# A change to a kernel

A Trainium2 kernel in raw Bass. Each change is traced through the code before it is run; then its result is given, and at the end why.

## The inputs

From the reference program:

~~~python
D_MODEL = 1024
BATCH = 1
SEQ = 1024
DEPTH = 1
HEAD_DIM = 64
DIL_GROUPS = ((128, 1), (512, 4), (2048, 16))
N_DIL_GROUPS = 3
A_HEADS_PER_GROUP = 4
A_HEADS = N_DIL_GROUPS * A_HEADS_PER_GROUP
A_WIDTH = A_HEADS * HEAD_DIM
A_OUT = A_HEADS_PER_GROUP * HEAD_DIM
SB_HEADS = 8
SB_WIDTH = SB_HEADS * HEAD_DIM
BLOCK = 128
ROPE_THETA = 10000.0
MEM_LEN = 256
X_HEADS = 4
X_HEAD_DIM = 128
X_WIDTH = X_HEADS * X_HEAD_DIM
D_FF = ((8 * D_MODEL // 3 + 127) // 128) * 128
CONV_WIDTH = 3
EPS = 1e-6
IN_COLS = 3 * A_WIDTH + 3 * SB_WIDTH + 2 * D_MODEL
CHUNK = 64
N_META = 16
Q_BLOCK = 128
NEG_INF = -1e30
ROPE_BASE = 10000.0
FOX_HEADS = 8
FOX_HEAD_DIM = D_MODEL // (2 * FOX_HEADS)
FOX_WIDTH = FOX_HEADS * FOX_HEAD_DIM
MLA_HEADS = 8
MLA_NOPE_DIM = 64
MLA_ROPE_DIM = 32
MLA_V_DIM = D_MODEL // (2 * MLA_HEADS)
MLA_Q_RANK = D_MODEL // 4
MLA_KV_RANK = D_MODEL // 8
MLA_QK_DIM = MLA_NOPE_DIM + MLA_ROPE_DIM
MLA_WIDTH = MLA_HEADS * MLA_V_DIM
D_IN = sum(IN_SPLITS)
def setup_inputs(seed=0):
    out = dict(first_inputs(seed))
    for name, value in second_inputs(seed + 1).items():
        if name != "x":
            out[name + "_2"] = value
    return out
def setup_inputs(seed=0):
    import zlib
    import numpy as np
    out = dict(_drawn_inputs(seed))
    spreads = {}
    factors = {'ln_mix_g': 3.94,
     'b_gate': 8.0,
     'ln_x_g': 8.0,
     'ln_mem_g': 8.0,
     'q_norm_2': 6.078,
     'kv_norm_2': 3.896,
     'ln_ffn_g': 5.76,
     'conv_b': 6.079}
    for name, (base, spread) in spreads.items():
        noise = np.random.default_rng([zlib.crc32(name.encode()), seed]).standard_normal(out[name].shape)
        drawn = base * np.exp(spread * noise) if base else spread * noise
        out[name] = __import__('jax').numpy.asarray(drawn.astype(out[name].dtype))
    for name, factor in factors.items():
        out[name] = (out[name] * factor).astype(out[name].dtype)
    return out
~~~

## The kernel

This version passes the check below. Parts that the changes do not touch are left out, as marked.

~~~python
from contextlib import ExitStack
import concourse.bass as bass
from concourse import mybir
F32 = mybir.dt.float32
F32R = mybir.dt.float32r
BF16 = mybir.dt.bfloat16
ACT = mybir.ActivationFunctionType
ALU = mybir.AluOpType
AX_X = mybir.AxisListType.X
P = 128
D = 1024
C = D // P
T = 1024
NT = T // P
HALF = 512
MEM = 256
META = 16
HD = 64
A_GROUPS = 3
A_DIL = (1, 4, 16)
# ... lines 21 to 35 left out
class Stage:
# ... lines 37 to 48 left out
    def slot(self, k):
        return (self.j0 + k) % 2
    def jobs_before(self, i, k):
        return (self.j0 + k) // 2 + i * (len(self.jobs) // 2)
    def done(self, i, k):
        kind = self.jobs[k]
# ... lines 55 to 127 left out
        for what in riders:
# ... lines 129 to 133 left out
    for what in first[0]:
        emit(*what)
    for what in first[1][:4]:
# ... lines 137 to 139 left out
    for what in rest[:3]:
# ... lines 141 to 155 left out
def x_order():
# ... lines 157 to 165 left out
    for h in range(2):
        for x, (half, j) in enumerate([(hf, j) for hf in range(2) for j in range(2)]):
# ... lines 168 to 176 left out
    return out
def program(nc, a, out):
    st_load = Stage(None, 1, ["x"] * 11, 0, 0)
# ... lines 180 to 186 stand in the diff
    st_sb = Stage(st_a[1], 2, list("wwwxo") * 2, 48, 6)
    st_g0 = Stage(st_sb, 1, list("wwxw"), 0, 3)
    st_g = Stage(st_g0, 7, list("w") + list("xxxxxxxw") + list("wxw"), 0, 4)
    st_g1 = Stage(st_g, 1, list("xxxxxxxw"), 0, 1)
    st_nx = Stage(st_g1, 1, ["o", "x"], 0, 0)
    X_JOBS = list("wwoooo") + list("xxxw") * 2
# ... lines 193 to 195 left out
    st_f0 = Stage(st_nf, 1, list("wwww"), 0, 4)
    st_ffn = Stage(st_f0, D_FF // 256 - 1, list("w") + list("xxxw") * 2 + list("www"), 0, 6)
    st_f1 = Stage(st_ffn, 1, list("xxxw") * 2, 0, 2)
# ... lines 199 to 203 left out
    st_fox = Stage(st_log, 2, list("wwwxoo") * 2, 116, 6)
    st_lat = Stage(st_fox, 1, list("wwww"), 2, 4)
# ... lines 206 to 208 left out
    st_mla = Stage(st_nkvm, 2, list("xwxwxoo") * 2, 116, 4)
# ... lines 210 to 214 left out
    scratch_c = nc.dram_tensor("decay_rows", (2, 8, T + META), F32, kind="Internal").ap()
    scratch_h = nc.dram_tensor("residual_spill", (P, C * T), F32, kind="Internal").ap()
    with ExitStack() as ctx:
        def sem(name):
            return ctx.enter_context(nc.semaphore(name))
# ... lines 220 to 222 left out
        hT = sb("hT", [P, C, T])
# ... lines 224 to 229 left out
        ident, ones = consts[:, 0, :], consts[:, 1, :]
# ... lines 231 to 258 left out
        with ExitStack() as s:
            qA = [[sb(f"qA{g}_{h}", [P, T], F32, s) for h in range(2 if g < 2 else 0)] for g in range(A_GROUPS)]
            kA = [sb(f"kA{g}", [P, T], F32, s) for g in range(A_GROUPS)]
            vA = [sb(f"vA{g}", [P, NT, MW], F32, s) for g in range(A_GROUPS)]
            pA = [sb(f"pA{n}", [P, HALF], F32, s) for n in range(3)]
            mA = [sb(f"mA{h}", [P, 24], F32, s) for h in range(2)]
            mtA = [sb(f"mtA{h}", [24, P], F32, s) for h in range(2)]
            cos_a = sb("cos_a", [P, T], F32, s)
# ... lines 267 to 273 stand in the diff
        with ExitStack() as s:
            sQ = [sb(f"sb_query_high{h}", [P, T], F32R, s) for h in range(2)]
            sK = [sb(f"sb_key_parts{h}", [P, T], F32R, s) for h in range(2)]
# ... lines 277 to 350 left out
        lat = nc.alloc_sbuf_tensor_at("latents", [P, 3, T + META], F32, offset=q_at)
        qMh = [over_h(f"qM_high{h}", [P, T]) for h in range(2)]
        qMl = [over_h(f"qM_low{h}", [P, T]) for h in range(2)]
# ... lines 354 to 359 stand in the diff
        w_landed = [sem(f"w_landed{n}") for n in range(2)]
        w_high = sem("w_high_ready")
        w_ready = sem("w_ready")
        tile_done = sem("tile_done")
        job_done = sem("job_done")
        job_free = [sem(f"job_free{n}") for n in range(2)]
        unit_done = sem("unit_done")
        unit_free = [sem(f"unit_free{n}") for n in range(4)]
        n_sq, sq_used, n_std, n_rs, n_tmp, n_hi, n_lo = (
            sem(x) for x in ("n_square", "n_square_used", "n_std", "n_rstd", "n_scaled", "n_high", "n_low"))
        spilled = sem("residual_spilled")
        a_q, a_row, a_pv, a_dve, a_y = (
            sem(x) for x in ("a_qk_ready", "a_shift_ready", "a_prob_used", "a_dve_step", "a_y_ready"))
        y_high, y_low, reloaded, g_t, g_h, g_m = (
            sem(x) for x in ("y_high_ready", "y_low_ready", "residual_reloaded", "mix_ready", "mix_high_ready",
                             "mix_low_ready"))
        w_part = sem("w_part_landed")
        x_neg, x_turned, x_pv, x_o, x_oh, x_ol = (
            sem(x) for x in ("x_minus_max_ready", "x_maxT_ready", "x_prob_used", "x_out_ready", "x_out_high_ready", "x_out_low_ready"))
        x_rows = [sem(f"x_rows_landed{h}") for h in range(2)]
        f_c, f_c1, f_act, f_prod, f_hi, f_lo = (
            sem(x) for x in ("conv_started", "conv_tap1", "silu_done", "act_ready", "act_high_ready",
                             "act_low_ready"))
        l_dve, l_act, l_cs, l_hl, l_spill = (
            sem(x) for x in ("decay_dve_step", "decay_act_step", "decay_scanned", "decay_split", "decay_spilled"))
        k_set, kx_in = sem("second_block_set"), [sem(f"key_rows_landed{h}") for h in range(2)]
        p_neg, p_turned, p_pv, p_den, p_u, p_dve, p_o, p_v = (
            sem(x) for x in ("p_minus_max_ready", "p_maxT_ready", "p_prob_used", "p_denominator_ready",
                             "p_numerator_ready", "p_dve_step", "p_out_ready", "p_v_ready"))
        p_exp, p_lo, p_vh, p_vm = (
            sem(x) for x in ("p_exp_done", "p_low_ready", "p_v_high_ready", "p_meta_v_high_ready"))
        f_qh, f_kh, f_kl, f_qk = (
            sem(x) for x in ("f_q_high_ready", "f_k_high_ready", "f_k_low_ready", "f_qk_parts_ready"))
        p_rows = [sem(f"p_rows_landed{h}") for h in range(2)]
        rope2_in, q_nope, k_nope, r_dve, q_rot, q_rh, m_qk = (
            sem(x) for x in ("rope2_landed", "q_nope_ready", "k_nope_ready", "rope_dve_step", "q_rope_ready",
# ... lines 396 to 401 stand in the diff
            sem(x) for x in ("sb_minus_abs", "sb_exp", "sb_log", "sb_softplus_ready", "sb_sums_done",
                             "sb_carry_ready", "sb_weights_used", "sb_carry_zeroed"))
        s_hi, s_lo, s_qh, s_kh, s_set = (
            sem(x) for x in ("sb_soft_high_ready", "sb_soft_low_ready", "sb_query_high_ready", "sb_key_high_ready",
                             "sb_constants_set"))
        masks_cast = sem("masks_cast")
        def wait_done(eng, st, i, k):
            w, v = st.done(i, k)
            eng.wait_ge(tile_done if w else job_done, v)
        def wait_pair(eng, st, i, k):
            eng.wait_ge(job_free[st.slot(k)], st.jobs_before(i, k))
        def wait_freed(eng, st, i, k):
            eng.wait_ge(job_free[st.slot(k)], st.jobs_before(i, k) + 1)
# ... lines 415 to 420 left out
        hv = hT[:, :, :]
# ... lines 422 to 449 left out
        def norm_act(act, name):
            st, src, width, _, d, dst, sq_, nrm_ = NORMS[name]
            call, base, split = NORM[name]
            cs, nt, rows = src.shape[1], max(width // P, 1), min(width, P)
# ... lines 454 to 469 left out
            nc.scalar.activation(std[0:rows, 0:nt], pair[st.slot(0)][0:rows, 0:2 * nt:2], ACT.Sqrt,
                                 scale=1.0 / d, bias=eps[0:rows, :]).then_inc(n_std, 1)
            act.wait_ge(n_std, call + 1)
            nc.scalar.sem_inc(job_free[st.slot(0)], 1)
            if not isinstance(dst, str):
                for c in range(cs):
                    act.wait_ge(n_tmp, base + c + 1)
                    nc.scalar.activation(dst[0][:, c, :], nrm_[c % 2][:, 0:width], ACT.Copy).then_inc(n_hi, 1)
        def norm_pe(pe, name):
            st, src, width, _, d, dst, sq_, nrm_ = NORMS[name]
            call, base, split = NORM[name]
            cs, nt, rows = src.shape[1], max(width // P, 1), min(width, P)
# ... lines 482 to 495 left out
            mm.then_inc(job_done, 1)
        def norm_dve(dve, name):
            st, src, width, g_, d, dst, sq_, nrm_ = NORMS[name]
            call, base, split = NORM[name]
            cs, nt, rows = src.shape[1], max(width // P, 1), min(width, P)
            wait_freed(dve, st, 0, 0)
            nc.vector.reciprocal(rstd[0:rows, 0:nt], std[0:rows, 0:nt]).then_inc(n_rs, 1)
            wait_done(dve, st, 0, 1)
            R = pair[st.slot(1)][:, 0:width]
            def low(c):
                dve.wait_ge(n_hi, split + c + 1)
                nc.vector.tensor_tensor(dst[1][:, c, :], nrm_[c % 2][:, 0:width],
                                        dst[0][:, c, :].bitcast(F32), ALU.subtract).then_inc(n_lo, 1)
            def add(c):
# ... lines 510 to 513 left out
            for c in range(cs):
# ... lines 515 to 520 left out
                to = src[:, c, :] if dst == "keep" else nrm_[c % 2][:, 0:width]
# ... lines 522 to 588 left out
        XS, NM, KV, NX, SB = st_load, st_nmem, st_kv, st_nmix, st_sb
# ... lines 590 to 733 left out
        def _(pool):
            def split(slot, n):
# ... lines 736 to 738 left out
                nc.gpsimd.tensor_tensor(WL[slot][:, :], w_raw[slot][:, :], WH[slot][:, :].bitcast(F32),
                                        ALU.subtract).then_inc(w_ready, 1)
# ... lines 741 to 774 left out
        def _(act):
            for k in range(11):
                wait_done(act, XS, 0, k)
                src = pair[XS.slot(k)]
                if k < 8:
                    dst = hT[:, :, k * P:(k + 1) * P]
# ... lines 781 to 784 left out
                nc.scalar.activation(dst, src.rearrange("p (c n) -> p c n", c=C), ACT.Copy).then_inc(job_free[XS.slot(k)], 1)
            act.wait_ge(c_ready, 1)
            for k in range(11):
                act.wait_ge(job_free[XS.slot(k)], XS.jobs_before(0, k) + 1)
            norm_act(act, "mem")
            with act.Fori(0, KV.iters) as i:
                wait_done(act, KV, i, 0)
                act.nop(nofuse=True)
                nc.scalar.activation(xkT[:, i, :], pair[KV.slot(0)][:, 0:MEM], ACT.Copy).then_inc(job_free[KV.slot(0)], 1)
                wait_done(act, KV, i, 1)
                act.nop(nofuse=True)
                nc.scalar.activation(xv[:, :, bass.ds(i * P, P)],
                                     pair[KV.slot(1)][:, 0:MEM].rearrange("p (t n) -> p t n", t=2),
                                     ACT.Copy).then_inc(job_free[KV.slot(1)], 1)
            norm_act(act, "mix")
            nc.scalar.preload_act_table_set("natural_log_exp_and_others")
# ... lines 801 to 809 stand in the diff
                n = -1
                for what in a_order():
                    if what[0] == "mt":
                        h = what[1]
# ... lines 814 to 820 stand in the diff
                    if what[0] != "p2":
                        continue
                    _, h, g, u, unit = what
# ... lines 824 to 831 left out
            act.wait_ge(a_y, 2)
            with act.Fori(0, SB.iters) as i:
                for q in range(2):
# ... lines 835 to 837 left out
                    for h in range(2):
                        for o in (0, HD):
                            nc.scalar.activation(sQ[h][o:o + HD, :], pair[SB.slot(J)][HD * h:HD * h + HD, :],
                                                 ACT.Copy, scale=HD ** -0.5).then_inc(s_qh, 1)
                    wait_done(act, SB, i, J + 1)
                    for h in range(2):
                        nc.scalar.activation(sK[h][0:HD, :], pair[SB.slot(J + 1)][HD * h:HD * h + HD, :], ACT.Copy)\
                            .then_inc(s_kh, 1)
                    nc.scalar.activation(sKH[:, :], pair[SB.slot(J + 1)], ACT.Copy).then_inc(s_kh, 1)
                    wait_done(act, SB, i, J + 2)
                    nc.scalar.activation(vtS[:, :], pair[SB.slot(J + 2)], ACT.Copy).then_inc(job_free[SB.slot(J + 2)], 1)
# ... lines 849 to 878 left out
                    nc.scalar.activation(yT[:, i * 2 + (2 + q), :], pair[SB.slot(J + 4)], ACT.Copy)\
                        .then_inc(job_free[SB.slot(J + 4)], 1)
# ... lines 881 to 884 left out
            for c in range(6):
                nc.scalar.activation(YH[:, c, :], yT[:, c, :], ACT.Copy).then_inc(y_high, 1)
            act.wait_ge(y_high, 6)
            act.wait_ge(y_low, 6)
            act.dma_start(hT[:, :, :].rearrange("p a b -> p (a b)"), scratch_h).then_inc(reloaded, 16)
            def gates(st, i, k, n, x):
# ... lines 891 to 893 left out
                nc.scalar.activation(sg[x][:, :], pair[st.slot(k)], ACT.Sigmoid,
                                     bias=vecs[:, bass.ds(n + (V_BGATE + x * C), 1)]).then_inc(job_free[st.slot(k)], 1)
            def mix_high(n):
                act.wait_ge(g_t, n + 1)
                nc.scalar.activation(mixH[:, 0, :], sg[0][:, :], ACT.Copy).then_inc(g_h, 1)
# ... lines 899 to 906 left out
            for p in range(2):
                X = st_x[p]
                for h in range(2):
                    wait_done(act, X, 0, h)
                    nc.scalar.activation(qX[h][:, :], pair[X.slot(h)], ACT.Copy).then_inc(job_free[X.slot(h)], 1)
# ... lines 912 to 981 left out
            def attend_act(st, i, q, pb, scale, k_u):
# ... lines 983 to 990 left out
                for what in PO:
                    if what[0] == "p2":
# ... lines 993 to 995 left out
                        rows = META if j < 0 else P
# ... lines 997 to 1007 left out
            with act.Fori(0, FOX.iters) as i:
                for q in range(2):
                    J, pb, U = 6 * q, i * 2 + q, 58 * q
                    wait_done(act, FOX, i, J)
                    for h in range(2):
                        for o in (0, HD):
                            nc.scalar.activation(QS[h][o:o + HD, :], pair[FOX.slot(J)][HD * h:HD * h + HD, :],
                                                 ACT.Copy, scale=HD ** -0.5).then_inc(f_qh, 1)
                    wait_done(act, FOX, i, J + 1)
                    wait_unit(act, FOX, i, U)
                    for h in range(2):
                        rows = slice(HD * h, HD * h + HD)
                        for src, cs in ((bank[FOX.bank(U)][rows, 0:META], slice(T, T + META)),
                                        (pair[FOX.slot(J + 1)][rows, :], slice(0, T))):
                            nc.scalar.activation(KS[h][0:HD, cs], src, ACT.Copy).then_inc(f_kh, 1)
                    wait_done(act, FOX, i, J + 2)
                    act.wait_ge(p_o, pb + 1)
                    nc.scalar.activation(vtF[:, :], pair[FOX.slot(J + 2)], ACT.Copy)\
                        .then_inc(job_free[FOX.slot(J + 2)], 1)
# ... lines 1027 to 1030 left out
            nc.scalar.activation(lat[:, 2, 0:T], pair[LAT.slot(1)], ACT.Copy).then_inc(job_free[LAT.slot(1)], 1)
# ... lines 1032 to 1034 left out
            for x in range(2):
                wait_done(act, LAT, 0, 2 + x)
                nc.scalar.activation(lat[:, x, 0:T], pair[LAT.slot(2 + x)], ACT.Copy).then_inc(job_free[LAT.slot(2 + x)], 1)
# ... lines 1038 to 1044 left out
            with act.Fori(0, MLA.iters) as i:
                for q in range(2):
                    J, pm = 7 * q, i * 2 + q
                    pb = i * 2 + (q + 4)
                    for h in range(2):
                        k = J + 2 * h
                        wait_done(act, MLA, i, k)
                        nc.scalar.activation(qMh[h][0:HD, :], pair[MLA.slot(k)][0:HD, :], ACT.Copy).then_inc(q_nope, 1)
# ... lines 1053 to 1059 left out
                        nc.scalar.activation(qMh[h][HD:96, :], dF[HD:96, :], ACT.Copy).then_inc(q_rh, 1)
# ... lines 1061 to 1063 left out
            act.dma_start(hT[:, :, :].rearrange("p a b -> p (a b)"), scratch_h).then_inc(reloaded, 16)
            act.wait_ge(p_o, 8)
            for c in range(C):
                if c == C - 1:
                    act.wait_ge(p_o, 9)
                nc.scalar.activation(NH[:, c, 0:T], oT[:, c, :], ACT.Copy).then_inc(o_high, 1)
            act.wait_ge(o_low, C)
            with act.Fori(0, OUT.iters) as i:
                for x in range(2):
                    wait_done(act, OUT, i, x)
                    act.nop(nofuse=True)
                    nc.scalar.activation(yF[:, bass.ds(i * 2 + x, 1), :].rearrange("p a b -> p (a b)"),
                                         pair[OUT.slot(x)], ACT.Copy).then_inc(job_free[OUT.slot(x)], 1)
# ... lines 1077 to 1079 left out
            for t in range(NT):
# ... lines 1081 to 1083 left out
                nc.scalar.activation(oc(4 + t % 2), pair[st_st.slot(t)], ACT.Copy).then_inc(out_ready, 1)
                act.wait_ge(out_ready, t + 1)
                nc.scalar.sem_inc(job_free[st_st.slot(t)], 1)
        @block.vector
        def _(dve):
# ... lines 1089 to 1097 left out
            for free in (s_abs, s_e, s_l, s_sp, s_tri, s_acc, s_pv, s_hi, s_lo):
                nc.vector.sem_inc(free, 4)
            for free, n in ((g_m, 1), (f_lo, 2), (p_pv, 4), (p_lo, 2), (p_o, 1)):
                nc.vector.sem_inc(free, n)
# ... lines 1102 to 1104 left out
            def link(ins):
                step[0] += 1
                ins.then_inc(a_dve, 1)
                dve.wait_ge(a_dve, step[0])
            dve.wait_ge(tile_done, KV.w0 + KV.iters * KV.tiles)
            for g in range(A_GROUPS):
                link(nc.vector.memset(vA[g][:, :, HD:P], 1.0))
            dve.wait_ge(spilled, 16)
            for g in range(A_GROUPS):
# ... lines 1114 to 1140 stand in the diff
                m = mA[h]
                if g == 2:
                    r = nc.vector.tensor_reduce(m[:, 16 + 4 * u:20 + 4 * u], b.rearrange("p (n c) -> p n c", n=4),
                                                AX_X, ALU.max)
# ... lines 1145 to 1152 left out
            def turned(A, p, h, unit):
                wait_unit(dve, A, 0, unit)
                nc.vector.tensor_scalar(mtA[h][:, :], bank[A.bank(unit)][0:24, 0:P], -1.0, None, ALU.mult)\
                    .then_inc(unit_free[A.bank(unit)], 1)
            def row(A, p, h):
                dve.wait_ge(a_rows[h], 48 * (p + 1))
                r0, r1, r2 = mrows
                link(nc.vector.tensor_tensor(r0.rearrange("o (a r) -> o r a", r=4), r0.rearrange("o (a r) -> o r a", r=4),
                                             r1.rearrange("o (r a) -> o r a", r=4), ALU.min))
                link(nc.vector.tensor_tensor(r0.rearrange("o (a r) -> o r a", r=16), r0.rearrange("o (a r) -> o r a", r=16),
                                             r2.rearrange("o (r a) -> o r a", r=16), ALU.min))
                link(nc.vector.tensor_copy(shift[h][HD:HD + 1, :], r0))
                nc.vector.tensor_tensor(shift[h][0:1, :], r0, shift[h][HD:HD + 1, :].bitcast(F32), ALU.subtract)\
                    .then_inc(a_row, 1)
            def gather(A, k, h, g):
                dil = A_DIL[g]
                u0, d0 = (0, HD) if h == 0 else (HD, 0)
                x = pair[A.slot(k)]
                for dst, s_ in ((acc_u[u0:u0 + HD, :], u0), (acc_d[u0:u0 + HD, :], d0)):
                    src = x[s_:s_ + HD, :]
                    if g == 0:
                        r = nc.vector.tensor_copy(dst, src)
                    else:
                        dst = dst.rearrange("p (a r) -> p r a", r=dil)
                        r = nc.vector.tensor_tensor(dst, src.rearrange("p (r a) -> p r a", r=dil), dst, ALU.add)
                link(r)
                nc.vector.sem_inc(job_free[A.slot(k)], 1)
            q_dst = lambda g: [(qA[g][h], slice(HD * h, HD * h + HD)) for h in range(2)]
# ... lines 1181 to 1208 stand in the diff
                nc.vector.sem_inc(a_y, 1)
            def soft_low(n0, n):
                c0 = sb_first(n)
# ... lines 1212 to 1216 left out
                nc.vector.tensor_tensor(spL[n % 3][:, c0:HALF], xS[n % 4][:, c0:HALF],
                                        spH[n % 3][:, c0:HALF].bitcast(F32), ALU.subtract).then_inc(s_lo, 1)
            def carry(n0, n):
# ... lines 1220 to 1223 left out
                if j:
                    acc = accS[chain][:, c0:HALF]
                    nc.vector.tensor_tensor(acc, acc, xS[n % 4][:, c0:HALF], ALU.add).then_inc(s_acc, 1)
                else:
                    nc.vector.sem_inc(s_acc, 1)
            link(nc.vector.memset(sQL[0][HD:P, :].bitcast(F32), 0.0))
            link(nc.vector.memset(sQL[1][0:HD, :].bitcast(F32), 0.0))
            link(nc.vector.tensor_copy(triR[:, :], neg_tri))
            nc.vector.sem_inc(s_set, 1)
            with dve.Fori(0, SB.iters) as i:
                for q in range(2):
# ... lines 1235 to 1237 left out
                    for h in range(2):
                        rows = slice(HD * h, HD * h + HD)
                        r = nc.vector.scalar_tensor_tensor(sQL[h][rows, :], pair[SB.slot(J)][rows, :], HD ** -0.5,
                                                           sQ[h][rows, :].bitcast(F32), ALU.mult, ALU.subtract)
                    r.then_inc(job_free[SB.slot(J)], 1)
# ... lines 1243 to 1246 left out
                    r.then_inc(job_free[SB.slot(J + 1)], 1)
# ... lines 1248 to 1254 left out
                    nc.vector.tensor_copy(vS[:, :, :].rearrange("p a b -> p (a b)"), pair[SB.slot(J + 3)])\
                        .then_inc(job_free[SB.slot(J + 3)], 1)
                    for n in range(24 + 1):
                        if n >= 1:
# ... lines 1259 to 1262 left out
                            nc.vector.scalar_tensor_tensor(x, bank[SB.bank(U + m)][:, c0:HALF], 0.0, x,
                                                           ALU.max, ALU.add).then_inc(s_sp, 1)
# ... lines 1265 to 1275 left out
            def mix(st, i, k, freed, n):
                for x in range(2):
                    wait_done(dve, st, i, k + x)
                    wait_freed(dve, st, i, freed[x])
                    nc.vector.tensor_tensor(sg[x][:, :], sg[x][:, :], pair[st.slot(k + x)], ALU.mult)\
                        .then_inc(job_free[st.slot(k + x)], 1)
                for x in range(2):
                    wait_freed(dve, st, i, k + x)
                nc.vector.tensor_tensor(sg[0][:, :], sg[0][:, :], sg[1][:, :], ALU.add).then_inc(g_t, 1)
# ... lines 1285 to 1297 left out
            for p in range(2):
                X = st_x[p]
                def output(h):
# ... lines 1301 to 1305 left out
                    nc.vector.reciprocal(dX[:, :], pair[X.slot(ku + 1)]).then_inc(job_free[X.slot(ku + 1)], 1)
                    wait_freed(dve, X, 0, ku + 1)
                    nc.vector.tensor_tensor(uX[:, :], pair[X.slot(ku)], dX[:, :], ALU.mult).then_inc(x_o, 1)
                    dve.wait_ge(x_o, 2 * p + h + 1)
                    nc.vector.sem_inc(job_free[X.slot(ku)], 1)
# ... lines 1311 to 1419 left out
            def attend_dve(st, i, q, pb, out_chunk):
# ... lines 1421 to 1427 left out
                for what in PO:
# ... lines 1429 to 1437 left out
                    elif what[0] == "lo":
# ... lines 1439 to 1441 left out
                        rows = META if j < 0 else P
# ... lines 1443 to 1486 left out
            with dve.Fori(0, FOX.iters) as i:
                for q in range(2):
# ... lines 1489 to 1497 left out
                    for h in range(2):
                        rows = slice(HD * h, HD * h + HD)
# ... lines 1500 to 1517 left out
            for src, wait_, lo, n in ((bank[LAT.bank(0)], wait_unit, T, META), (pair[LAT.slot(0)], wait_done, 0, T)):
                wait_(dve, LAT, 0, 0)
                nc.vector.tensor_tensor(uF[R0:R1, 0:n], src[R0:R1, 0:n], rope_m[R0:R1, lo:lo + n], ALU.mult)
                nc.vector.tensor_tensor(dF[R0:R1, 0:n], src[R1:R2, 0:n], rope_m[R1:R2, lo:lo + n], ALU.mult)\
                    .then_inc(unit_free[LAT.bank(0)] if n == META else job_free[LAT.slot(0)], 1)
# ... lines 1523 to 1526 left out
                nc.vector.tensor_tensor(uF[R0:R1, 0:n], uF[R0:R1, 0:n], dF[R0:R1, 0:n], ALU.add).then_inc(l_dve, 1)
# ... lines 1528 to 1540 left out
            nc.vector.sem_inc(q_rot, 1)
# ... lines 1542 to 1550 left out
            with dve.Fori(0, MLA.iters) as i:
                for q in range(2):
                    J, pm, U = 7 * q, i * 2 + q, 58 * q
                    pb = i * 2 + (q + 4)
                    for h in range(2):
# ... lines 1556 to 1567 left out
                        nc.vector.tensor_tensor(qMl[h][0:HD, :], src[0:HD, :], qMh[h][0:HD, :].bitcast(F32), ALU.subtract)\
                            .then_inc(job_free[MLA.slot(k)], 1)
# ... lines 1570 to 1572 left out
                        nc.vector.tensor_tensor(kMl[h][0:HD, 0:T], src[0:HD, :], kMh[h][0:HD, 0:T].bitcast(F32),
                                                ALU.subtract).then_inc(job_free[MLA.slot(k + 1)], 1)
                        dve.wait_ge(q_rh, n + 1)
                        nc.vector.tensor_tensor(qMl[h][R0:R1, :], rt1[R0:R1, :], qMh[h][R0:R1, :].bitcast(F32),
                                                ALU.subtract).then_inc(m_qk, 1)
# ... lines 1578 to 1598 left out
        def _(pe):
            pe.wait_ge(c_landed, 16 * 4)
            pe.wait_ge(c_ready, 1)
            for k in range(11):
# ... lines 1603 to 1605 left out
                for c in range(C):
                    t_ = nc.tensor.transpose(pair[XS.slot(k)][:, c * r:(c + 1) * r], x_in[k % 4][0:r, c * P:(c + 1) * P],
                                             ident[0:r, 0:r])
                t_.then_inc(job_done, 1)
            norm_pe(pe, "mem")
            with pe.Fori(0, KV.iters) as i:
# ... lines 1612 to 1614 left out
                s_ = (KV.w0 + 1) % 2
                for t in range(2):
                    for c in range(C):
                        o = pair[KV.slot(1)][:, t * P:(t + 1) * P]
                        xh, xl = MH[:, c, t * P:(t + 1) * P], ML[:, c, t * P:(t + 1) * P]
                        nc.tensor.matmul(o, xh, WH[s_][:, c * P:(c + 1) * P], start=(c == 0), stop=False)
                        nc.tensor.matmul(o, xl, WH[s_][:, c * P:(c + 1) * P], start=False, stop=False)
                        mm = nc.tensor.matmul(o, xh, WL[s_][:, c * P:(c + 1) * P], start=False, stop=(c == C - 1))
                mm.then_inc(tile_done, 1)
            norm_pe(pe, "mix")
            for p in range(2):
# ... lines 1626 to 1640 stand in the diff
                        pe.wait_ge(a_q, 6 * p + 2 * g + 2)
                        wait_bank(pe, A, 0, unit)
                        b = bank[A.bank(unit)]
                        per = 4 if g == 2 else 2
                        for x in range(per):
# ... lines 1646 to 1649 left out
                            elif t % (NT // A_DIL[g]) == 0:
                                o, ks, mk = b[:, x * 256 + P:x * 256 + 256], t * P, m_own
                            else:
                                o, ks, mk = b[:, x * 256:x * 256 + 256], (t - 1) * P, m_band
                            nc.tensor.matmul(o, q_, kA[g][:, ks:(t + 1) * P], start=True, stop=False)
# ... lines 1655 to 1661 stand in the diff
                        wait_bank(pe, A, 0, unit)
                        nc.tensor.transpose(bank[A.bank(unit)][0:24, 0:P], mA[h][:, :], ident).then_inc(unit_done, 1)
                    elif what[0] == "p2":
                        _, h, g, u, unit = what
# ... lines 1666 to 1669 left out
                        for x in range(per):
# ... lines 1671 to 1675 left out
                            else:
                                lt = NT // A_DIL[g]
                                n = P if t % lt == lt - 1 else 2 * P
                                o, mk = b[:, x * 256:x * 256 + n], m_bandT[:, 0:n]
                                sh = shift[h][:, :].rearrange("k (a r) -> k r a", r=A_DIL[g])[
                                    :, t // lt, (t % lt) * P:(t % lt) * P + n]
                            nc.tensor.matmul(o, k_, qA[g][h][:, t * P:t * P + n], start=True, stop=False)
                            nc.tensor.matmul(o, identb, mk, start=False, stop=False)
                            mm = nc.tensor.matmul(o.rearrange("p (r a) -> p r a", r=2) if g == 2 else o,
                                                  sel[:, :], sh, start=False, stop=True)
# ... lines 1686 to 1695 stand in the diff
                        lt = NT // A_DIL[g]
                        y = pair[A.slot(k)]
                        for x in range(per):
# ... lines 1699 to 1702 left out
                                                  start=(g == 2 or t % lt == 0), stop=True, skip_group_check=True)
                            if g < 2 and t % lt != lt - 1:
                                mm = nc.tensor.matmul(y[:, (t + 1) * P:(t + 2) * P], v_,
# ... lines 1706 to 1712 stand in the diff
                    n0 = i * 48 + U + 4
                    for w in range(3):
                        dense(pe, SB, i, J + w, 3 * q + w, NH, NL)
# ... lines 1716 to 1746 left out
                    def products(n):
# ... lines 1748 to 1750 left out
                        r0 = HD * h
                        nc.tensor.matmul(pair[SB.slot(J + 4)][r0:r0 + HD, half * HALF + c0:(half + 1) * HALF],
                                         vS[:, j, r0:r0 + HD], aS[n % 3][:, c0:HALF], start=(step == 0),
# ... lines 1754 to 1759 stand in the diff
                    wait_pair(pe, SB, i, J + 3)
                    for t in range(NT):
                        mm = nc.tensor.transpose(pair[SB.slot(J + 3)][:, t * P:(t + 1) * P], vtS[:, t * P:(t + 1) * P],
                                                 ident)
                    mm.then_inc(job_done, 1)
# ... lines 1765 to 1790 left out
            for p in range(2):
# ... lines 1792 to 1794 left out
                for what in XO:
# ... lines 1796 to 1804 left out
                    elif what[0] == "mt":
# ... lines 1806 to 1808 left out
                        nc.tensor.transpose(bank[X.bank(unit)][0:NT, 0:P], mXn[h][:, :], ident).then_inc(unit_done, 1)
# ... lines 1810 to 1850 left out
            def attend_pe(st, i, q, pb, first_pass, second_pass, m_q, m_k, k_v, k_u, ready):
# ... lines 1852 to 1856 left out
                for what in PO:
# ... lines 1858 to 1861 left out
                    if what[0] == "vtm":
                        wait_unit_freed(pe, st, i, U)
                        wait_bank(pe, st, i, U + 1)
                        nc.tensor.transpose(b[0:META, 0:P], vtm[:, :], ident).then_inc(unit_done, 1)
# ... lines 1866 to 1885 left out
                    elif what[0] == "p2":
# ... lines 1887 to 1891 left out
                        ks, rows = (slice(T, T + META), META) if j < 0 else (slice(j * P, (j + 1) * P), P)
# ... lines 1893 to 1897 left out
                    elif what[0] == "pv":
# ... lines 1899 to 1907 left out
                        rows, t = (META, NT) if j < 0 else (P, j)
# ... lines 1909 to 1986 left out
def constants():
# ... lines 1988 to 1995 left out
        np.eye(P, dtype=np.float32),
# ... lines 1997 to 2005 left out
    cos_a, sin_a = np.cos(ang).astype(np.float32), (np.sin(ang) * sign).astype(np.float32)
# ... lines 2007 to 2012 left out
def kernel(**inputs):
# ... lines 2014 to 2018 left out
    for name, value in [(n, inputs[n]) for n in _INS] + [("vecs", vectors(inputs))] + sorted(constants().items()):
        value = np.ascontiguousarray(value)
        arrays[f"in_{name}"] = value
        views[name] = nc.dram_tensor(f"in_{name}", value.shape, mybir.dt.from_np(value.dtype),
                                     kind="ExternalInput").ap()
# ... lines 2024 to 2027 left out
~~~

## The check

Each version is built for the chip and then run in the instruction-level simulator with its race detector on. The run must end, and the outputs must be finite and agree with the reference within bounds. A version can fail by a data race, a semaphore race, a deadlock, NaN or inf, wrong values, a read of memory that it has not written, or a refusal by the build. The simulator fills memory that was never written with NaN and refuses most reads of bytes that still belong to an earlier tile. The race detector takes semaphore waits and drains, with what follows from them, as order. Queue order serves between TensorE's matmuls and transposes, except in the row-tile case below; on another engine it does not order a compute instruction's write after an earlier compute instruction's read, whatever the distance. It also counts as data races, when nothing orders them, two engines on one PSUM bank and 32-partition quadrant, reads included; two matmuls from different row tiles of one tiling mode into one bank and quadrant; and two Pool instructions in which different Q7 cores both read or both write the same 16 partitions, the cores being counted from each operand's start partition. A wait on an engine's compute instruction covers its earlier compute instructions. Most reads of SBUF or PSUM bytes last written under another tensor's name are refused, padding included.

## Change 1, to the kernel above

~~~diff
--- before.py
+++ after.py
@@ -180,7 +180,7 @@
     st_nmem = Stage(st_load, 1, ["o", "x"], 0, 0)
     st_kv = Stage(st_nmem, 4, ["w", "w"], 0, 2)
     st_nmix = Stage(st_kv, 1, ["o", "x"], 0, 0)
-    A_JOBS = list("wwwwxwwwxwwx") + ["o"] * 6
+    A_JOBS = list("wwwwwwwwwx") + ["o"] * 6
     A_UNITS = 10 + 10 + 2 + 20
     st_a = [Stage(st_nmix, 1, A_JOBS, A_UNITS, 9)]
     st_a.append(Stage(st_a[0], 1, A_JOBS, A_UNITS, 9))
@@ -267,7 +267,8 @@
             sin_a = sb("sin_a", [P, T], F32, s)
         vtmp = hT[:, 2, :]
         rot1 = acc_u = hT[:, 3, :]
-        rot2 = acc_d = hT[:, 4, :]
+        swap = [hT[:, 4, :], hT[:, 5, :]]
+        acc_d = hT[:, 4, :]
         qA[2] += [hT[:, 6 + h, :] for h in range(2)]
         mrows = [hT[HD:HD + 1, c, :] for c in (2, 5, 3)]
         yT = hT
@@ -354,6 +355,7 @@
         ps = ctx.enter_context(nc.psum_tensor("ps", [P, 8, HALF], F32))
         pair = [ps[:, 2 * n:2 * n + 2, :].rearrange("p a b -> p (a b)") for n in range(2)]
         bank = [ps[:, 4 + n, :] for n in range(4)]
+        turned_v = ps[:, 6:8, :].rearrange("p a b -> p (a b)")
         c_landed = sem("c_landed")
         c_ready = sem("c_ready")
         x_landed = [sem(f"x_landed{n}") for n in range(4)]
@@ -396,6 +398,7 @@
                              "q_rope_high_ready", "m_qk_parts_ready"))
         o_high, o_low, y_out, n_add = sem("o_high_ready"), sem("o_low_ready"), sem("y_ready"), sem("n_added")
         out_ready, out_stored = sem("out_ready"), [sem(f"out_stored{n}") for n in range(2)]
+        a_swap, a_turn, a_vfree = (sem(x) for x in ("a_swapped_ready", "a_values_turned", "a_values_taken"))
         a_rows = [sem(f"a_row_landed{n}") for n in range(2)]
         rope_in = sem("rope_tables_landed")
         s_abs, s_e, s_l, s_sp, s_tri, s_acc, s_pv, s_zero = (
@@ -801,9 +804,20 @@
             act.wait_ge(spilled, 16)
             for p in range(2):
                 A = st_a[p]
-                for g, k in enumerate((2, 6, 10)):
-                    dil = A_DIL[g]
+                for g in range(A_GROUPS):
+                    for x in range(2):
+                        n, k = 6 * p + 2 * g + x, 3 * g + x
+                        wait_done(act, A, 0, k)
+                        if n >= 2:
+                            act.wait_ge(a_q, n - 1)
+                        for q4 in range(4):
+                            o, s_ = 32 * q4, 32 * (q4 ^ 1)
+                            nc.scalar.activation(swap[n % 2][o:o + 32, :], pair[A.slot(k)][s_:s_ + 32, :], ACT.Copy)\
+                                .then_inc(a_swap, 1)
+                    dil, k = A_DIL[g], 3 * g + 2
                     wait_done(act, A, 0, k)
+                    if g:
+                        act.wait_ge(a_turn, 2 * p + g)
                     nc.scalar.activation(vtmp[:, :].rearrange("p (r a) -> p r a", r=dil),
                                          pair[A.slot(k)].rearrange("p (a r) -> p r a", r=dil),
                                          ACT.Copy).then_inc(job_free[A.slot(k)], 1)
@@ -814,7 +828,7 @@
                         wait_unit_freed(act, A, 0, what[2])
                         if 2 * p + h:
                             act.wait_ge(a_row, 2 * p + h)
-                        wait_done(act, A, 0, 11)
+                        wait_done(act, A, 0, 9)
                         for g in range(A_GROUPS):
                             act.dma_start(mrows[g].rearrange("o (a b) -> o a b", b=P), mtA[h][8 * g:8 * g + 8, :])\
                                 .then_inc(a_rows[h], 16)
@@ -1114,27 +1128,29 @@
                 for h in range(2):
                     link(nc.vector.memset(qA[g][h][HD * (1 - h):HD * (1 - h) + HD, :], 0.0))
             dve.wait_ge(rope_in, 32)
-            def rope(A, k, dst, g):
-                dil = A_DIL[g]
+            def rope(A, p, k, dst, g):
+                dil, n = A_DIL[g], 6 * p + 2 * g + k % 3
                 wait_done(dve, A, 0, k)
-                x = pair[A.slot(k)]
-                nc.vector.tensor_tensor(rot1[:, :], x, cos_a[:, :], ALU.mult)
-                for q4 in range(4):
-                    o, s_ = 32 * q4, 32 * (q4 ^ 1)
-                    r = nc.vector.tensor_tensor(rot2[o:o + 32, :], x[s_:s_ + 32, :], sin_a[s_:s_ + 32, :], ALU.mult)
-                link(r)
+                nc.vector.tensor_tensor(rot1[:, :], pair[A.slot(k)], cos_a[:, :], ALU.mult)
+                dve.wait_ge(a_swap, 4 * n + 4)
+                rot2 = swap[n % 2]
+                link(nc.vector.tensor_tensor(rot2[:, :], rot2[:, :], sin_a[:, :], ALU.mult))
                 nc.vector.sem_inc(job_free[A.slot(k)], 1)
                 for to, rows in dst:
                     r = nc.vector.tensor_tensor(to[rows, :].rearrange("p (r a) -> p r a", r=dil),
                                                 rot1[rows, :].rearrange("p (a r) -> p r a", r=dil),
-                                                rot2[rows, :].rearrange("p (a r) -> p r a", r=dil), ALU.add)
+                                                rot2[rows, :].rearrange("p (a r) -> p r a", r=dil), ALU.subtract)
                 link(r)
                 nc.vector.sem_inc(a_q, 1)
-            def values(A, k, g):
-                wait_done(dve, A, 0, k)
+            def values(A, p, g):
+                if g < 2:
+                    dve.wait_ge(a_turn, 2 * p + g + 1)
+                    src, taken = turned_v, a_vfree
+                else:
+                    wait_done(dve, A, 0, 9)
+                    src, taken = pair[A.slot(9)], job_free[A.slot(9)]
                 nc.vector.tensor_copy(vA[g][:, :, :].rearrange("p t (s d) -> p t s d", s=3)[:, :, 0:3:2, :],
-                                      pair[A.slot(k)].rearrange("p (t s d) -> p t s d", s=2, d=HD))\
-                    .then_inc(job_free[A.slot(k)], 1)
+                                      src.rearrange("p (t s d) -> p t s d", s=2, d=HD)).then_inc(taken, 1)
             def maxima(A, h, g, u, unit):
                 wait_unit(dve, A, 0, unit)
                 b = bank[A.bank(unit)]
@@ -1181,28 +1197,28 @@
             k_dst = lambda g: [(kA[g], slice(0, P))]
             for p in range(2):
                 A = st_a[p]
-                rope(A, 0, q_dst(0), 0)
-                rope(A, 1, k_dst(0), 0)
-                rope(A, 3, q_dst(1), 1)
-                values(A, 4, 0)
-                rope(A, 5, k_dst(1), 1)
-                rope(A, 7, q_dst(2), 2)
-                values(A, 8, 1)
-                rope(A, 9, k_dst(2), 2)
+                rope(A, p, 0, q_dst(0), 0)
+                rope(A, p, 1, k_dst(0), 0)
+                rope(A, p, 3, q_dst(1), 1)
+                values(A, p, 0)
+                rope(A, p, 4, k_dst(1), 1)
+                rope(A, p, 6, q_dst(2), 2)
+                values(A, p, 1)
+                rope(A, p, 7, k_dst(2), 2)
                 seq = a_order()
                 for what in seq:
                     if what[0] == "p1":
                         _, h, g, u, unit = what
                         maxima(A, h, g, u, unit)
                     elif what[0] == "vt2":
-                        values(A, 11, 2)
+                        values(A, p, 2)
                     elif what[0] == "mt":
                         turned(A, p, what[1], what[2])
                     elif what[0] == "row":
                         row(A, p, what[1])
                     elif what[0] == "pv" and what[3] == A_LAST[what[2]]:
                         dve.wait_ge(a_pv, 20 * p + what[4] + 1)
-                        gather(A, 12 + 3 * what[1] + what[2], what[1], what[2])
+                        gather(A, 10 + 3 * what[1] + what[2], what[1], what[2])
                 link(nc.vector.reciprocal(acc_d[:, :], acc_d[:, :]))
                 dve.wait_ge(spilled, 16)
                 link(nc.vector.tensor_tensor(yT[:, p, :], acc_u[:, :], acc_d[:, :], ALU.mult))
@@ -1626,15 +1642,23 @@
                 A = st_a[p]
                 def proj(k, w):
                     dense(pe, A, 0, k, w, NH, NL, ready=NORM["mix"][2])
-                def turn_values(k, g):
-                    wait_freed(pe, A, 0, (2, 6, 10)[g])
-                    wait_pair(pe, A, 0, k)
+                def turn_values(g):
+                    wait_freed(pe, A, 0, 3 * g + 2)
+                    if g < 2:
+                        if 2 * p + g:
+                            pe.wait_ge(a_vfree, 2 * p + g)
+                        to, done = turned_v, a_turn
+                    else:
+                        wait_pair(pe, A, 0, 9)
+                        to, done = pair[A.slot(9)], job_done
                     for t in range(NT):
-                        mm = nc.tensor.transpose(pair[A.slot(k)][:, t * P:(t + 1) * P], vtmp[:, t * P:(t + 1) * P], ident)
-                    mm.then_inc(job_done, 1)
-                for k, (kind, n) in enumerate((("w", 0), ("w", 1), ("w", 2), ("w", 3), ("t", 0), ("w", 4), ("w", 5),
-                                               ("w", 6), ("t", 1), ("w", 7), ("w", 8))):
-                    proj(k, n) if kind == "w" else turn_values(k, n)
+                        mm = nc.tensor.transpose(to[:, t * P:(t + 1) * P], vtmp[:, t * P:(t + 1) * P], ident)
+                    mm.then_inc(done, 1)
+                for n in range(9):
+                    proj(n, n)
+                    if n in (3, 6):
+                        turn_values(n // 3 - 1)
+                pe.wait_ge(a_vfree, 2 * p + 2)
                 for what in a_order():
                     if what[0] == "p1":
                         _, h, g, u, unit = what
@@ -1655,7 +1679,7 @@
                             mm = nc.tensor.matmul(o, identb, mk, start=False, stop=True)
                         mm.then_inc(unit_done, 1)
                     elif what[0] == "vt2":
-                        turn_values(11, 2)
+                        turn_values(2)
                     elif what[0] == "mt":
                         _, h, unit = what
                         wait_unit_freed(pe, A, 0, last_p1[h])
@@ -1686,10 +1710,13 @@
                         mm.then_inc(unit_done, 1)
                     elif what[0] == "pv":
                         _, h, g, u, n, unit = what
-                        k = 12 + 3 * h + g
+                        k = 10 + 3 * h + g
                         if u == 0:
                             wait_pair(pe, A, 0, k)
-                            wait_freed(pe, A, 0, (4, 8, 11)[g])
+                            if g < 2:
+                                pe.wait_ge(a_vfree, 2 * p + g + 1)
+                            else:
+                                wait_freed(pe, A, 0, 9)
                         m = p * 20 + n
                         wait_unit_freed(pe, A, 0, unit)
                         per = 4 if g == 2 else 2
@@ -1706,7 +1733,6 @@
                                                       pA[m % 3][:, x * 256 + P:x * 256 + 256],
                                                       start=True, stop=False, skip_group_check=True)
                         mm.then_inc(a_pv, 1)
-            pe.wait_ge(s_set, 1)
             with pe.Fori(0, SB.iters) as i:
                 for q in range(2):
                     J, U = 5 * q, 24 * q
@@ -1754,6 +1780,7 @@
                                          stop=(j == 0), skip_group_check=True).then_inc(s_pv, 1)
                     wait_freed(pe, SB, i, J)
                     wait_freed(pe, SB, i, J + 1)
+                    pe.wait_ge(s_set, 1)
                     scores(0)
                     scores(1)
                     wait_freed(pe, SB, i, J + 2)
~~~

### Trace

1. The hunks in order.
- `A_JOBS` goes from 18 jobs to 16; nine "w" and six "o" stay, "x" falls from 3 to 1. `A_UNITS` stays 42.
- `swap` names hT chunks 4 and 5. `acc_d` stays chunk 4.
- `turned_v` is `ps[:, 6:8]`, which is bank[2] and bank[3].
- New semaphores: `a_swap`, `a_turn`, `a_vfree`.
- ACT now copies each q/k projection with 32-row blocks swapped, from PSUM to `swap[n % 2]`, and waits `a_turn` before it reuses `vtmp`. Its row wait moves from job 11 to job 9.
- DVE `rope` does the sine multiply in SBUF and subtracts. `values` reads `turned_v` or job 9.
- DVE job numbers and the gather base (12 to 10) change.
- PE `turn_values` writes `turned_v` or job 9. There is a new wait on `a_vfree`.
- The vt2 and pv indices change. `s_set` is waited for later in SB.

2. Job counts. Jobs before st_a[0] are 11 + 2 + 8 + 2 = 23, so j0 = 23, then 39, and SB starts at 55 (59 before). The parity is unchanged, and 16 is even. Does each job free its slot once? Jobs 0, 1, 3, 4, 6 and 7 are freed by `rope`, jobs 2, 5 and 8 by the ACT copy into `vtmp`, job 9 by `values(A, p, 2)`, and jobs 10 to 15 by `gather`. That makes sixteen frees. "w" jobs keep their nine tiles, and only job 9 increments `job_done`, matching the one "x". The body of `done` is partly left out, but kinds and increments agree.

3. `turned_v` against the unit banks. For p = 0 no earlier stage has units, so banks 6 and 7 are idle. `turn_values(0)` then `turn_values(1)`: the second waits `a_vfree >= 1`. Before the first unit, `pe.wait_ge(a_vfree, 2 * p + 2)` asks for 2, and `values` has then read both. For p = 1, the PE has passed `proj(1)`, whose slot 0 needs job 15 of p = 0 freed. That `sem_inc` follows DVE's linked gather, which covers the earlier maxima and turned reads. The ACT copy of job 2 lies behind all ACT p2 reads. The banks are ordered.

4. `vtmp` reuse. At g = 1 of p = 0, ACT waits `a_turn >= 1`, and at g = 2 it waits for 2, so the transposes have read it. The `vt2` transposes wait on job 8 freed, and `wait_done(act, A, 0, 9)` precedes the DMA into chunk 2, which is `mrows[0]`. That closes.

5. Sign of the rotation. Old: `x[s_]*sin[s_]`, added. New: `x[s_]*sin[o]`, subtracted. The table is built with a `sign` factor on the sine, and its exact layout is left out. If the partner blocks carry opposite signs, the two agree. The values are plausible.

6. Now the reads of the projection itself, job 0 of p = 0, n = 0, slot 23 % 2 = 1, so `pair[1]` is banks 2 and 3. PE finishes with `tile_done`. On ACT: `wait_done(act, A, 0, k)`, the `if n >= 2` wait is skipped, and then
`nc.scalar.activation(swap[n % 2][o:o + 32, :], pair[A.slot(k)][s_:s_ + 32, :], ACT.Copy)`
reads all four quadrants, one per copy. On DVE: `wait_done(dve, A, 0, k)`, then
`nc.vector.tensor_tensor(rot1[:, :], pair[A.slot(k)], cos_a[:, :], ALU.mult)`
reads the same two banks in all four quadrants. Its wait on `a_swap` stands after this instruction: `dve.wait_ge(a_swap, 4 * n + 4)`.
Does anything put one before the other? DVE waits for `rope_in` and the tile. ACT waits for `spilled` and the tile. Neither waits on the other's access of this job. ACT's first increment, `a_swap`, is waited for only behind the DVE read. DVE's `job_free` and `a_q` come later still, and ACT does not wait for them at n = 0.

7. Does a later trip close it? At n = 2 (job 3), ACT waits `a_q >= 1`, which is rope 0 finished, not the multiply of rope 2. At n = 5 (job 7), it waits `a_q >= 4`, again rope n - 2 or earlier. The same open pair stands on all twelve ropes. Both operations are reads, but the check counts two engines on one bank and quadrant as a race when nothing orders them, reads included. The Trainium skill's PSUM page says the same of the silicon: a ScalarE read with a VectorE read on one bank and 32-partition quadrant raises PSUM_COLLISION and returns wrong data. In the SB stage, where both engines read one projection, the DVE form also takes `sQ` as operand, a dependence that forces a wait. Here `rot1` depends on nothing from ACT.

8. Second place: chunk 4 is both `acc_d` and `swap[0]`. In p = 1, n = 6, ACT writes `swap[0]` after `wait_done` on job 0 and `a_q >= 5`, long since met. Job 0 has index 39, slot 1, and needs only the frees up to job 14 (index 37). DVE may still have gather of job 15, then `reciprocal(acc_d...)` and `yT[:, p, :] = acc_u * acc_d` ahead. `act.wait_ge(a_y, 2)` stands only after both passes, though lines 824 to 831 are left out. On the printed lines, that is an unordered write after read, and a second race.

9. Other swap buffers. `swap[1]` (chunk 5) for n = 7 waits `a_q >= 6`. `mrows[1]` in chunk 5 was read by DVE's `row`, whose `a_row` ACT waits for only up to 2p + h before a later DMA, but job 1's tile needs gather 15 freed, behind both rows. Within a pass, ACT's write at n waits `a_q >= n - 1`, so rope n - 2 has consumed the buffer. The DMA into chunk 5 waits on job 9, whose `wait_pair` needs job 7 freed (indices 32 and 30 share slot 0; job 8 at index 31 does not). Job 7's `job_free` follows the linked in-place multiply, but the final subtraction on `swap[1]` for n = 5 comes after it. The DMA also needs the turned maxima of g = 2, which need that key, so it is ordered.

10. Operands. ACT reads PSUM and writes SBUF at quadrant starts, so the partition shift is legal. The in-place multiply has both inputs at partition 0. `turned_v` is written in 128-column pieces, each inside one bank.

11. `s_set` later. `dense` uses NH, NL and the weights only. The wait still precedes `scores(0)`, which needs `sQL`, and the later `sums`, which need `triR`. That closes.

12. Weighing. The collision of step 6 holds for every rope and is met first, at job 0 of the first pass. The `acc_d` overlap of step 8 comes later and is also a data race. Nothing printed suggests a deadlock or a build refusal ahead of them. The forecast is a data race reported on the PSUM banks of `pair[1]`, between ACT's swap copy and DVE's cosine multiply.

Verdict before the run: it fails with a data race (chance of passing: 4 in 100).

### Result

The version failed with a data race.

~~~text
PsumBankConflict: PSUM bank conflict (core 0): DVE READ(ps) and the earlier Activation READ(ps) both use PSUM bank 2, partitions 0-31, and nothing orders them: the earlier instruction is Activation instruction #55 and engine DVE is only synchronized with Activation instructions through #53.
Prior Instruction I-1263 : ACT Activation out=[dt.float32@hT_set+266240:[[8192, 32], [1, 1024]]] in=[dt.float32@ps_set+1024:[[4096, 32], [1, 1024]], 0, 1, 0] func=ActivationFunctionType.Copy  update:S[a_swapped_ready]++1
Current Instruction I-4350 : DVE TensorTensor wait:S[tile_done]>=9 out=[dt.float32@hT_set+3072:[[8192, 128], [1, 1024]]] in=[dt.float32@ps_set+1024:[[4096, 128], [1, 1024]], dt.float32@cos_a_set:[[1024, 128], [1, 1024]]] op=AluOpType.mult 
~~~

## Trying a fix

Step 6: Activation #55 is the second `swap` copy, on bank 2, partitions 0-31; DVE's cosine multiply is I-4350. The `a_swap` wait must precede that read in all twelve ropes. Step 8's `acc_d` overlap also needs `a_y` from pass 0 before `swap[0]` is rewritten.

~~~diff
--- before.py
+++ after.py
@@ -805,4 +805,6 @@
             for p in range(2):
                 A = st_a[p]
+                if p:
+                    act.wait_ge(a_y, 1)
                 for g in range(A_GROUPS):
                     for x in range(2):
@@ -1132,6 +1134,6 @@
                 dil, n = A_DIL[g], 6 * p + 2 * g + k % 3
                 wait_done(dve, A, 0, k)
+                dve.wait_ge(a_swap, 4 * n + 4)
                 nc.vector.tensor_tensor(rot1[:, :], pair[A.slot(k)], cos_a[:, :], ALU.mult)
-                dve.wait_ge(a_swap, 4 * n + 4)
                 rot2 = swap[n % 2]
                 link(nc.vector.tensor_tensor(rot2[:, :], rot2[:, :], sin_a[:, :], ALU.mult))
~~~

Each cosine multiply now follows all four copies of its projection. ACT's copies wait only for rope n - 2 or earlier, so no cycle forms. The `a_y` wait covers the last gather, reciprocal and output multiply; none of them needs ACT's second pass. No count changes. The remaining risk is the sine layout, likely opposite in partner blocks, and ordering in left-out lines. Chance of passing: 84 in 100.

The patched version passed the check.

The pass confirms that all twelve cosine multiplies are ordered behind their swap copies and that no deadlock follows; the patched version was not run on a chip. It cures the fault and keeps the swap through ACT. It gives up the overlap of DVE's multiply with ACT's copies of the same projection. The sentence above that ACT's copies wait only for rope n - 2 or earlier holds for `a_q` alone: the tile of job 3, at n = 2, needs job 1's slot, which rope n - 1 frees. That rope still comes before rope n, so no cycle forms. The `a_y` wait follows from step 8, but no run tested it alone, so its need is not proven by the check.

## Why change 1 failed

The deciding rule is the check's own: two engines on one PSUM bank and quadrant race when nothing orders them, reads included. Before the change, DVE alone read the q and k projections, and ACT read only the v ones. A chip would be harmed where the reads overlap: the Trainium skill's PSUM page measures ScalarE-read with VectorE-read on one bank and quadrant as PSUM_COLLISION with wrong data.

The trace in hindsight. The verdict was right. Step 6 decided it, and step 7 showed that no later wait orders the two reads; both hold. Recounted: j0 is 23, 39 and 55 for the two passes and SB; job 14 has index 37, and the frees number sixteen.

Step 5 rested on the left-out sine layout; the patched version keeps `ALU.subtract` and passed, which settles it. Step 7's aside on SB rested on left-out waits.

Step 8's second race, ACT writing chunk 4 while DVE may still use `acc_d`, was not reported, since the failing run stopped earlier. In the patched version `act.wait_ge(a_y, 1)` at the start of the second pass orders that write, so the pass does not show whether the check would have reported it.

To carry over. When a change lets a second engine read a PSUM tile that one engine used to read alone, look for a wait that orders the two reads in each bank and quadrant. A shared wait on the producer does not do it, and a wait placed after the read comes too late.
